# A change to a kernel

A Trainium2 kernel in Tile for eight cores. Each change is traced through the code before it is run; then its result is given, and at the end why.

## The inputs

From the reference program:

~~~python
D_MODEL = 1024
BATCH = 1
SEQ = 256
DEPTH = 2
GRID_W = 64
N_MEM = 256
HEAD_DIM = 64
N_MIX_HEADS = D_MODEL // HEAD_DIM
ML_HEADS = (3 * N_MIX_HEADS) // 8
NA_HEADS = (N_MIX_HEADS - ML_HEADS) // 2
GLA_HEADS = N_MIX_HEADS - ML_HEADS - NA_HEADS
ML_DIM = ML_HEADS * HEAD_DIM
NA_DIM = NA_HEADS * HEAD_DIM
GLA_DK = HEAD_DIM // 2
GLA_KDIM = GLA_HEADS * GLA_DK
GLA_VDIM = GLA_HEADS * HEAD_DIM
D_MIX = ML_DIM + NA_DIM + GLA_VDIM
GLA_RANK = 16
GLA_TAU = 16.0
NA_KH_MAX = 8
NA_KW = 16
ML_CHUNK = 128
GLA_CHUNK = 64
X_HEADS = 4
X_HEAD_DIM = D_MODEL // X_HEADS
D_FF = ((8 * D_MODEL // 3 + 127) // 128) * 128
EPS = 1e-6
IN_SIZES = (ML_DIM, ML_DIM, ML_DIM, ML_DIM, 4 * ML_HEADS,
            NA_DIM, NA_DIM, NA_DIM,
            GLA_KDIM, GLA_KDIM, GLA_VDIM, GLA_VDIM, 2 * GLA_RANK)
IN_COLS = sum(IN_SIZES)
kernel_name = 'hybrid_mlstm_natten_gla_encoder'
~~~

The reference program's inputs, by name, type and shape, before any split over the cores:

~~~text
x: bfloat16 [1, 256, 1024]
mem: bfloat16 [1, 256, 1024]
mix_norm_g: bfloat16 [2, 1024]
w_in: bfloat16 [2, 1024, 3512]
ml_conv_w: bfloat16 [2, 3, 768]
ml_conv_b: bfloat16 [2, 768]
ml_gate_b: bfloat16 [2, 4, 6]
ml_norm_g: bfloat16 [2, 384]
na_rpb: bfloat16 [2, 5, 15, 31]
gla_a_w2: bfloat16 [2, 2, 16, 160]
gla_a_b: bfloat16 [2, 2, 160]
gla_norm_g: bfloat16 [2, 320]
w_out: bfloat16 [2, 1024, 1024]
xattn_norm_g: bfloat16 [2, 1024]
mem_norm_g: bfloat16 [2, 1024]
w_xq: bfloat16 [2, 1024, 1024]
w_xk: bfloat16 [2, 1024, 1024]
w_xv: bfloat16 [2, 1024, 1024]
w_xo: bfloat16 [2, 1024, 1024]
ffn_norm_g: bfloat16 [2, 1024]
w_up: bfloat16 [2, 1024, 5632]
ffn_conv_w: bfloat16 [2, 3, 2816]
ffn_conv_b: bfloat16 [2, 2816]
w_down: bfloat16 [2, 2816, 1024]
final_norm_g: bfloat16 [1024]
~~~

## The kernel

This version passes the check below. Parts that the changes do not touch are left out, as marked.

~~~python
import numpy as np
import ml_dtypes
import concourse.bass as bass
from concourse import mybir
ALU = mybir.AluOpType
ACT = mybir.ActivationFunctionType
AX = mybir.AxisListType
BF = mybir.dt.bfloat16
F32 = mybir.dt.float32
F16 = mybir.dt.float16
GROUPS = [list(range(8))]
ALL = ("core_a", "core_b", "hbm")
PAIR = ("core_a", "core_b")
EPS = 1e-6
NEG = -1e30
FT = [(0, 128), (128, 128), (256, 96)]
def input_shard_spec():
    return {
        "w_out": (None, None, ALL),
        "w_xq": (None, None, PAIR),
        "w_xk": (None, None, PAIR),
        "w_xv": (None, None, PAIR),
        "w_xo": (None, PAIR, None),
        "ffn_conv_w": (None, None, ALL),
        "ffn_conv_b": (None, ALL),
        "w_down": (None, ALL, None),
    }
# ... lines 28 to 46 left out
class Kernel:
    def __init__(self, tc, ins, outs, pool, ps):
        self.tc, self.nc, self.ins, self.out = tc, tc.nc, ins, outs[0]
        self.pool, self.psp = pool, ps
        self.gate = None
    def sb(self, shape, dt=BF, name=None, bufs=None, tag=None):
        kw = {} if bufs is None else {"bufs": bufs}
        return self.pool.tile(shape, dt, name=name, tag=tag or name, **kw)
    def big(self, shape, name):
        return self.pool.tile(shape, F16, name=name, tag="big", bufs=3)
    def ps(self, shape, dt=F32):
        return self.psp.tile(shape, dt, name="mm", tag="mm", bufs=6)
    def bg(self, shape, dt=F32):
        return self.psp.tile(shape, dt, name="bg", tag="bg", bufs=2)
    def load(self, out, in_):
        i = self.nc.sync.dma_start(out=out, in_=in_)
        if self.gate is not None:
            self.after(i, self.gate, mybir.DependencyClass.Sync)
    def setup(self):
        nc, ins = self.nc, self.ins
# ... lines 67 to 69 left out
        self.W = [dict(), dict()]
        W = self.W
# ... lines 72 to 94 left out
        bmr = self.sb([128, 2, 2, 4, 64], BF, "bmr")
        small = []
        def later(out, in_):
            small.append((out, in_))
# ... lines 99 to 139 left out
        self.ident = cb[:, 0:128]
# ... lines 141 to 143 left out
        self.mf = bass.AP(cb[:].tensor, cb[:, 512:640].offset, [list(cb[:].ap[0]), [0, 2], [1, 128]])
# ... lines 145 to 147 left out
        self.onesb = self.sb([128, 256], BF, "onesb")
# ... lines 149 to 168 left out
        self.onesm = self.sb([128, 1], BF, "onesm")
# ... lines 170 to 188 left out
    def consts(self):
        nc = self.nc
        cf = self.sb([128, 128], F32, "cf")
        nc.vector.tensor_copy(cf[:], self.ident)
        self.identf = cf[:]
        self.identh_t = self.sb([128, 128], F16, "identh")
        nc.gpsimd.tensor_copy(self.identh_t[:], self.ident)
        self.identh = self.identh_t[:]
    def params(self):
        nc, R, W = self.nc, self.raw, self.W
# ... lines 199 to 210 left out
        for l in range(2):
            W[l].update(nb=nb[:, 2 + l:3 + l], nbi=nb[:, l:l + 1], ng=ngf[:, l, :, :], w2=w2f[:, l, :, :], bmr=R["bmr"][:, l],
                        cw=[v1[:, 3 * l + t:3 * l + t + 1] for t in range(3)], cb=v1[:, 6 + l:7 + l])
    def params2(self, order, order2):
        nc, W = self.nc, self.W
        p = self.ps([128, 32], BF)
        self.after(nc.tensor.transpose(p[:], self.raw["rbt"][:], self.cb[0:32, 0:32]), order)
        vc = self.sb([128, 32], F32, "vc")
        self.i_vc = nc.vector.tensor_copy(vc[:], p[:])
        self.after(self.i_vc, order2)
        self.i_yt = order
        self.gown = [vc[:, i:i + 1] for i in (0, 2, 4, 1, 3, 5)]
        self.vc = vc
        for l in range(2):
            W[l]["fb"] = [vc[0:n, 14 + 8 * k + l:15 + 8 * k + l] for k, (o, n) in enumerate(FT)]
    def load_mixer(self, l):
        nc, ins, w = self.nc, self.ins, self.W[l]
# ... lines 228 to 233 left out
        tw = self.sb([128, 8, 320], BF, f"tw{l}")
# ... lines 235 to 257 left out
    def prep_mixer(self, l):
        nc, w = self.nc, self.W[l]
        bm = self.sb([128, 2, 256], BF, f"bm{l}")
        nm = self.nat
        nb = bass.AP(nm.tensor, nm.offset, [list(nm.ap[0]), [0, 8], [1, 64]])
        nc.gpsimd.tensor_tensor(out=bm[:].rearrange("p b (r c) -> p (b r) c", r=4), in0=w["bmr"].rearrange("p b r c -> p (b r) c"), in1=nb, op=ALU.add)
        w["bm"] = bm
    def load_mem(self, l, *names):
        for nm in names:
            t = self.sb([128, 8, 256], BF, f"{nm}{l}")
            self.load(t[:], self.ins[nm][l].rearrange("(k p) c -> p k c", p=128))
            self.W[l][nm] = t
            if self.small:
                self.load(*self.small.pop(0))
    def load_rest(self, l):
        nc, ins, w = self.nc, self.ins, self.W[l]
# ... lines 274 to 279 left out
        src = ins["w_out"][l]
# ... lines 281 to 292 left out
        dn = self.sb([128, 3, 1024], BF, f"dn{l}", tag="t_dn")
# ... lines 294 to 296 left out
    def prep_ffn(self, l):
        nc, w, vc = self.nc, self.W[l], self.vc
        fd = self.sb([128, 3, 3, 128], BF, f"fd{l}")
        idb = bass.AP(self.ident.tensor, self.ident.offset, [list(self.ident.ap[0]), [0, 3], [1, 128]])
        for k in range(3):
            c = vc[:, 8 + 8 * k + 3 * l:11 + 8 * k + 3 * l]
            cb = bass.AP(c.tensor, c.offset, [list(c.ap[0]), [1, 3], [0, 128]])
            i = nc.gpsimd.tensor_tensor(out=fd[:, k, :, :], in0=idb, in1=cb, op=ALU.mult)
            self.after(i, self.i_pow)
        w["fd"] = fd
    def rsqrt(self, ms, cols, name, eps=True):
        nc = self.nc
        if eps:
            m = self.sb([128, cols], F32, name + "m", bufs=2)
            nc.gpsimd.tensor_scalar(out=m[:], in0=ms, scalar1=EPS, scalar2=None, op0=ALU.add)
            ms = m[:]
        r = self.sb([128, cols], F32, name, bufs=2)
        self.i_pow = nc.gpsimd.tensor_tensor(out=r[:], in0=ms, in1=self.mhalf[:, 0:cols], op=ALU.pow)
        return r
# ... lines 316 to 326 left out
        ss = self.sb([128, 2], F32, "ss0")
# ... lines 328 to 331 left out
        hx = self.sb([128, 8, 256], F16, "hx", bufs=2)
        lo = self.sb([128, 8, 256], F16, "hxl")
# ... lines 334 to 347 left out
    def own(self):
        nc = self.nc
        h = self.sb([128, 256], F32, "hown", bufs=2)
        p = self.ps([128, 256], BF)
        for b in range(2):
            self.after(nc.tensor.transpose(p[:, b * 128:b * 128 + 128], self.x_own[:, b, :], self.ident), self.i_yt)
        self.after(nc.vector.tensor_copy(h[:], p[:]), self.i_vc)
        self.set_h(h)
    def warm(self, func, t):
        d = self.sb([1, 1], F32, "dummy", bufs=2)
        return self.nc.scalar.activation(d[:], t[0:1, 0:1], func)
    def after(self, a, b, kind=mybir.DependencyClass.NoSync):
        self.tc.add_manual_dep(a.ins if hasattr(a, "ins") else a, (b.ins if hasattr(b, "ins") else b).name, mybir.DependencyInfo(kind, mybir.DependencyReason.DATA), reason="order")
    def busy(self, rhs, n, order=None, p=None):
        p = p or self.bg([128, 256])
        for _ in range(n):
            i = self.nc.tensor.matmul(p[:, 0:rhs.shape[-1]], lhsT=self.onesb[:, 0:128], rhs=rhs, start=True, stop=True)
            if order is not None:
                self.after(i, order)
        return i
    def rbc(self, r, name="rb", ps=None):
        nc = self.nc
        d = self.sb([128, 2, 128], F32, "dg", bufs=2)
        i, c = self.identf, r[:]
        self.i_dg = nc.vector.tensor_tensor(out=d[:], in0=bass.AP(i.tensor, i.offset, [list(i.ap[0]), [0, 2], [1, 128]]), in1=bass.AP(c.tensor, c.offset, [list(c.ap[0]), [1, 2], [0, 128]]), op=ALU.mult)
        p = (ps or self.ps)([128, 256])
        self.i_rb = nc.tensor.matmul(p[:], lhsT=self.onesf, rhs=d[:].rearrange("p b f -> p (b f)"), start=True, stop=True)
        rb = self.sb([128, 256], F32, name, bufs=(2 if name == "rb" else 1))
        self.i_rbc = nc.scalar.copy(rb[:], p[:])
        return rb
    def set_h(self, h):
        nc = self.nc
        self.h = h
        self.g = self.gown[self.stage]
        self.stage += 1
        self.hg = self.sb([128, 256], F32, "hg", bufs=2)
        self.i_set = nc.vector.tensor_scalar(out=self.hg[:], in0=h[:], scalar1=self.g, scalar2=None, op0=ALU.mult)
    def gather_h(self, p, two=False, nxt=None, fill=None):
        nc, tc = self.nc, self.tc
        n = 2 if two else 1
        hb = self.sb([128, 256], F16, "hb", bufs=2)
        nc.vector.scalar_tensor_tensor(out=hb[:], in0=p[:], scalar=self.g, in1=self.hg[:], op0=ALU.mult, op1=ALU.add)
        hf = self.sb([128, 256], F32, "hown", bufs=2)
        nc.vector.tensor_tensor(out=hf[:], in0=p[:], in1=self.h[:], op=ALU.add)
        sq = self.sb([128, 256], F16, "sq", bufs=2)
        nc.scalar.activation(sq[:], hf[:], ACT.Square)
        if two:
            hl = self.sb([128, 256], F16, "hl")
            nc.vector.scalar_tensor_tensor(out=hl[:], in0=hf[:], scalar=self.g, in1=hb[:], op0=ALU.mult, op1=ALU.subtract)
        q = self.ps([128, 2])
        for b in range(2):
            i_q = nc.tensor.matmul(q[:, b:b + 1], lhsT=sq[:, b * 128:b * 128 + 128], rhs=self.onesm[:], start=True, stop=True)
        so = self.sb([128, 2], F32, "so", bufs=2)
        nc.vector.tensor_scalar(out=so[:], in0=q[:], scalar1=EPS / 8, scalar2=None, op0=ALU.add)
        if nxt is not None:
            self.warm(nxt, so)
        if fill is not None:
            self.mem_mm(fill[0], self.mark, fill[1])
        else:
            self.busy(hb[:], 14)
        hx = self.sb([128, 8, 256], F16, "hx", bufs=2)
        st = self.sb([128, 8, 2], F32, "st", bufs=2)
        dst, src = [hx, st], [hb, so]
        if two:
            lo = self.sb([128, 8, 256], F16, "hxl")
            dst.append(lo)
            src.append(hl)
        with tc.collective(replica_groups=GROUPS, shared_outs=[d[:] for d in dst], sems=len(dst)) as cc:
            inc = [cc.remote_dma_broadcast_einops(d[:], a[:], remote_sem=c, repeat="R p f -> S p R f") for d, a, c in zip(dst, src, cc.sems)]
            for d, c, i in zip(dst, cc.sems, inc):
                cc.wait_inc(c, i, acquire=[d[:]])
        self.set_h(hf)
        ss = self.sb([128, 2], F32, "ss", bufs=2)
        nc.vector.tensor_reduce(out=ss[:], in_=st[:].rearrange("p r b -> p b r"), axis=AX.X, op=ALU.add)
        r = self.rsqrt(ss[:], 2, "r", eps=False)
        return ((hx, lo) if two else (hx,)), r
    def alltoall(self, src, f, fill=None):
        if fill is None:
            self.busy(src[:, 7, :], 12)
        else:
            self.mem_mm(1, fill, "0")
        dst = self.big([128, 8, f], f"rcv{f}")
        with self.tc.collective(replica_groups=GROUPS, shared_outs=[dst[:]], sems=1) as cc:
            (r1,) = cc.sems
            i1 = cc.remote_dma_broadcast_einops(dst[:], src[:], remote_sem=r1, rearrange="R p S f -> S p R f")
            cc.wait_inc(r1, i1, acquire=[dst[:]])
        return dst
    def mixer(self, l, hx, r):
        nc, w, tc = self.nc, self.W[l], self.tc
        precise = l == 0
        DT = F32 if precise else F16
        identd = self.identf if precise else self.identh
        xp, vt, vn = self.xpad[0], self.v[l], self.vn
        nh = len(hx)
        def feat(wt, m, nh=nh, order=None):
            p = self.ps([128, 256])
            for k in range(8):
                for a in range(nh):
                    i = nc.tensor.matmul(p[0:m, :], lhsT=wt[:, k, :], rhs=hx[a][:, k, :], start=(k == 0 and a == 0), stop=(k == 7 and a == nh - 1))
                    if order is not None:
                        self.after(i, order)
                        order = None
                    self.mark = i
            return p
        p_q2 = feat(w["fq2"], 100, order=self.i_rb if l == 0 else None)
        if l == 1:
            self.gate = self.mark
            self.load_mem(1, "w_xv")
            self.load_rest(1)
            self.gate = None
        p_q1 = feat(w["fq1"], 128)
        rb = self.rb0 if l == 0 else self.rbc(r)
        i = nc.gpsimd.tensor_copy(w["fk2"][:, :, 32:64], w["fk2"][:, :, 0:32])
        if l == 0:
            i_k2 = i
        else:
            p_k2 = feat(w["fk2"], 64, order=self.i_rb)
        rr2 = self.sb([128, 4], F32, "rr2")
        nc.vector.tensor_tensor(out=rr2[:, 0:2], in0=r[:], in1=r[:], op=ALU.mult)
# ... lines 467 to 469 left out
        if l == 0:
            self.params()
            self.after(i_k2, self.i_w2)
        zi = self.ps([128, 2, 256])
        for i in range(2):
            if l == 1 and i == 0:
                i_k2 = self.mark
            i_zi = nc.tensor.matmul(zi[:, i, :], lhsT=w["w2"][64:100, i, :], rhs=ga[64:100, :], start=True, stop=True)
            if l == 1:
                self.after(i_zi, i_k2)
        sz = self.sb([128, 256], F32, "sz")
        i_sz = nc.scalar.activation(sz[0:97, :], zi[0:97, 0, :], ACT.Softplus, scale=-1.0, bias=w["nb"][0:97, :])
        P = self.sb([128, 256], F32, "P")
        nc.vector.tensor_tensor_scan(out=P[0:97, :], data0=self.onesf_t[0:97, :], data1=sz[0:97, :], initial=0.0, op0=ALU.mult, op1=ALU.add)
        R = slice(64, 97)
        cn = self.sb([128, 1], F32, "cn")
        nc.vector.scalar_tensor_tensor(out=cn[R, :], in0=P[R, 255:256], scalar=self.sgn[R, 1:2], in1=w["nbi"][R, :], op0=ALU.mult, op1=ALU.add)
        nc.vector.tensor_tensor(out=P[96:97, :], in0=P[96:97, :], in1=sz[96:97, :], op=ALU.subtract)
        A = self.sb([128, 256], F32, "A")
        nc.vector.scalar_tensor_tensor(out=A[R, :], in0=P[R, :], scalar=self.sgn[R, 0:1], in1=zi[R, 1, :], op0=ALU.mult, op1=ALU.add)
        M = self.Mt
        nc.vector.tensor_tensor_scan(out=M[64:65, :], data0=self.zf[64:65, :], data1=A[64:65, :], initial=cn[64:65, :], op0=ALU.add, op1=ALU.max)
        nc.vector.tensor_tensor_scan(out=M[96:97, ::-1], data0=self.zf[96:97, :], data1=A[96:97, ::-1], initial=cn[96:97, :], op0=ALU.add, op1=ALU.max)
        nc.vector.tensor_tensor(out=xp[:, 1:257], in0=p_q1[:], in1=rb[:], op=ALU.mult)
        cv = self.sb([128, 256], F32, "cv")
        nc.vector.tensor_scalar(out=cv[:], in0=xp[:, 0:256], scalar1=w["cw"][0], scalar2=w["cb"], op0=ALU.mult, op1=ALU.add)
        for t in (1, 2):
            nc.vector.scalar_tensor_tensor(out=cv[:], in0=xp[:, t:t + 256], scalar=w["cw"][t], in1=cv[:], op0=ALU.mult, op1=ALU.add)
        th = self.sb([128, 256], F32, "th")
        self.after(nc.scalar.activation(th[:], cv[:], ACT.Tanh, scale=0.5), i_sz)
        qk = self.sb([64, 2, 256], DT, "qk")
        for i in range(2):
            h = slice(64 * i, 64 * i + 64)
            nc.vector.scalar_tensor_tensor(out=qk[:, i, :], in0=th[h, :], scalar=1.0, in1=cv[h, :], op0=ALU.add, op1=ALU.mult)
        if l == 0:
            p_k2 = feat(w["fk2"], 64, order=i_zi)
        p_k1 = feat(w["fk1"], 128, 1)
        xn = self.sb([64, 2, 256], F16, "xn")
        og = self.sb([128, 2, 2, 64], F32, "og")
        for b in range(2):
            p = self.ps([128, 320])
            for k in range(8):
                for a in range(nh):
                    n = 320 if a == 0 else 256
                    self.mark = nc.tensor.matmul(p[:, 0:n], lhsT=hx[a][:, k, b * 128:b * 128 + 128], rhs=w["tw"][:, k, 0:n], start=(k == 0 and a == 0), stop=(k == 7 and a == nh - 1))
            nc.scalar.activation(vt[:, b, 0, 0:64], p[:, 0:64], ACT.Copy, scale=r[:, b:b + 1])
            nc.scalar.activation(vt[:, b, 1, 0:64], p[:, 64:128], ACT.Copy, scale=rr2[:, b:b + 1])
            nc.scalar.activation(vn[:, b, 0:64], p[:, 256:320], ACT.Copy, scale=r[:, b:b + 1])
            nc.scalar.activation(og[:, b, :, :], p[:, 128:256].rearrange("p (t c) -> p t c", t=2), ACT.Copy, scale=r[:, b:b + 1])
        pS = self.ps([128, 2, 256])
        for j in range(2):
            nc.tensor.matmul(pS[:, j, :], lhsT=qk[:, 1, j * 128:j * 128 + 128], rhs=qk[:, 0, :], start=True, stop=True)
        pA = self.ps([128, 2, 2, 33])
        for b in range(2):
            nc.tensor.transpose(pA[:, 0, b, :], A[R, b * 128:b * 128 + 128], self.identf[R, R])
        av = self.sb([128, 2, 2], F32, "av")
        nc.vector.tensor_copy(av[:], pA[:, 0, :, 0:33:32])
        pm = []
        for d in range(2):
            p = self.ps([128, 3, 128])
            inv = self.invf if d == 0 else self.invb
            order = (0, 1, 1) if d == 0 else (0, 0, 1)
            for c, i in enumerate(order):
                if c != 1:
                    nc.tensor.matmul(p[:, c, :], lhsT=self.ident, rhs=inv, start=True, stop=False)
                i_pm = nc.tensor.matmul(p[:, c, :], lhsT=self.selrow[d][:], rhs=M[:, i * 128:i * 128 + 128], start=(c == 1), stop=True)
            pm.append(p)
        fl = self.sb([128, 256], F32, "fl")
        nc.vector.scalar_tensor_tensor(out=fl[R, :], in0=P[R, :], scalar=self.sgn[R, 0:1], in1=M[R, :], op0=ALU.mult, op1=ALU.subtract)
        nc.scalar.activation(fl[R, :], fl[R, :], ACT.Exp, bias=w["nbi"][R, :])
        e = self.sb([128, 2, 3, 128], F32, "e", tag="e")
        s = self.sb([128, 2, 3, 128], DT, "s")
        parts = [(0, 0, 0, 2), (0, 1, 2, 3), (1, 0, 0, 1), (1, 1, 1, 3)]
        for d, j, c0, c1 in parts:
            i_e = nc.scalar.activation(e[:, d, c0:c1, :], pm[d][:, c0:c1, :], ACT.Exp, scale=-1.0, bias=av[:, j, d:d + 1])
            i0 = 128 if (d == 0 and j == 1) else 0
            i1 = 128 if (d == 1 and j == 0) else 256
            nc.vector.scalar_tensor_tensor(out=s[:, d, c0:c1, :], in0=pS[:, j, i0:i1].rearrange("p (a f) -> p a f", f=128), scalar=1.0 / 32, in1=e[:, d, c0:c1, :], op0=ALU.mult, op1=ALU.mult)
        if l == 0:
            self.mem_prep(i_pm, i_e)
        nc.vector.tensor_tensor(out=P[32:64, :], in0=P[32:64, :], in1=sz[32:64, :], op=ALU.subtract)
        dm = self.sb([64, 1], F32, "dm")
        nc.vector.tensor_tensor(out=dm[:], in0=P[0:64, 192:193], in1=P[0:64, 64:65], op=ALU.subtract)
        Y = self.sb([64, 2, 128], F32, "Y")
        for b in range(2):
            nc.vector.tensor_scalar(out=Y[:, b, :], in0=P[0:64, b * 128:b * 128 + 128], scalar1=P[0:64, 64 + b * 128:65 + b * 128], scalar2=None, op0=ALU.subtract)
        eq = self.sb([64, 256], F32, "eq")
        ek = self.sb([64, 256], F32, "ek")
        nc.scalar.activation(ek[:], Y[:].rearrange("p b f -> p (b f)"), ACT.Exp, scale=self.sg[:, 1:2])
        nc.scalar.activation(eq[:], Y[:].rearrange("p b f -> p (b f)"), ACT.Exp, scale=self.sg[:, 0:1])
        cx = self.sb([64, 1], F32, "cx")
        nc.scalar.activation(cx[:], dm[:], ACT.Exp, scale=-1.0 / 16)
        qd = self.sb([64, 256], DT, "qd")
        kd = self.sb([64, 256], DT, "kd")
# ... lines 564 to 609 left out
        def ngb(i):
            a = w["ng"][:, i, :]
            return bass.AP(a.tensor, a.offset, [list(a.ap[0]), [0, 2], [1, 64]])
# ... lines 613 to 615 left out
        dn = self.sb([128, 2, 2], F32, "dn")
# ... lines 617 to 634 left out
        sq = self.sb([128, 2, 2, 64], F32, "hsq")
        ss = self.sb([128, 4], F32, "hss")
# ... lines 637 to 660 left out
        self.pk = self.bg([128, 256])
# ... lines 662 to 667 left out
        src, dst = [], []
# ... lines 669 to 678 left out
                dst.append(self.sb([n, 8, 256], F16, f"gl{i}", tag="mf" if i == 0 else "hxl"))
        with tc.collective(replica_groups=GROUPS, shared_outs=[d[:] for d in dst], sems=len(dst)) as cc:
            inc = [cc.remote_dma_broadcast_einops(d[:], a[:], remote_sem=c, repeat="R p f -> S p R f") for d, a, c in zip(dst, src, cc.sems)]
            for d, c, i in zip(dst, cc.sems, inc):
                cc.wait_inc(c, i, acquire=[d[:]])
        if l == 0:
            self.mem_scale(0, i_yl, 6)
# ... lines 686 to 693 left out
        mm = []
# ... lines 695 to 702 left out
        return p
    def mem_stats(self, order):
        nc = self.nc
        junk = self.big([128, 1024], "junk")
        ss = self.sb([128, 2], F32, "mss")
        for b in range(2):
            self.after(nc.scalar.activation(junk[:], self.mem_sb[:, b, :], ACT.Square, scale=1.0 / 32, accum_out=ss[:, b:b + 1]), order)
        self.mr = self.rsqrt(ss[:], 2, "mrr")
    def mem_prep(self, order, order2):
        nc = self.nc
        pr = self.bg([128, 24], BF)
        nc.tensor.transpose(pr[:], self.raw["ra"][:], self.cb[0:24, 0:24])
        mg = self.sb([128, 24], F32, "mg")
# ... lines 716 to 718 left out
        gl = self.sb([128, 24], F32, "mgd")
        nc.vector.tensor_tensor(out=gl[:], in0=gc[:], in1=mg[:], op=ALU.subtract)
        gh = self.sb([128, 24], F32, "mgh")
        nc.vector.tensor_tensor(out=gh[:], in0=gc[:], in1=gl[:], op=ALU.subtract)
        gl = self.sb([128, 24], F32, "mgl")
        nc.vector.tensor_tensor(out=gl[:], in0=mg[:], in1=gh[:], op=ALU.subtract)
        self.mg = (gh, gl)
        mt = self.sb([128, 8, 256], BF, "memT")
        self.mem_tr = [None, None]
        for k in range(0, 8, 4):
            p = self.bg([128, 4, 256], BF)
            for a in range(4):
                for b in range(2):
                    i = self.mem_tr[k // 4] = nc.tensor.transpose(p[:, a, b * 128:b * 128 + 128], self.mem_sb[:, b, (k + a) * 128:(k + a) * 128 + 128], self.ident)
                    self.after(i, order)
            for a in range(0, 4, 2):
                self.after(nc.scalar.copy(mt[:, k + a:k + a + 2, :], p[:, a:a + 2, :]), order2)
        self.memT = mt
    def mem_scale(self, l, gate=None, free=0):
        nc, mt = self.nc, self.memT
        mh = self.sb([128, 8, 256], F16, "mh", tag="xm")
        ml = self.sb([128, 8, 256], F16, "ml")
        for k in range(8):
            for t, g in zip((mh, ml), self.mg):
                i = nc.vector.tensor_scalar(out=t[:, k, :], in0=mt[:, k, :], scalar1=g[:, 8 + 8 * l + k:9 + 8 * l + k], scalar2=None, op0=ALU.mult)
                if gate is not None and k >= free:
                    self.after(i, gate)
        self.mhl = [mh, ml]
        if l == 0:
            self.mem_v(gate)
    def mem_v(self, gate):
        mh, ml = self.mhl
        mv = self.sb([128, 8, 256], F16, "mv")
        self.after(self.nc.vector.tensor_tensor(out=mv[:], in0=mh[:], in1=ml[:], op=ALU.add), gate)
        self.mhl.append(mv)
    def mem_mm(self, l, gate, part):
        nc, w = self.nc, self.W[l]
        mh, ml = self.mhl[0:2]
        mv = self.mhl[-1]
        def mm(*a, **k):
            i = nc.tensor.matmul(*a, **k)
            if gate is not None:
                self.after(i, gate)
        if "kT" not in w:
            w["kT"] = self.sb([128, 2, 256], F16, f"kT{l}")
            w["kL"] = self.sb([128, 2, 256], F16, f"kL{l}")
        kT, kL = w["kT"], w["kL"]
        for m in [m for m in range(2) if str(m) in part]:
            p = self.pk if m == l else self.bg([128, 256])
            for k in range(8):
                for a, t in enumerate((mh, ml)):
                    mm(p[:], lhsT=w["w_xk"][:, k, m * 128:m * 128 + 128], rhs=t[:, k, :], start=(k == 0 and a == 0), stop=(k == 7 and a == 1))
            kf = self.sb([128, 256], F32, "kf")
            nc.vector.tensor_tensor(out=kf[:], in0=p[:], in1=self.mrb[:], op=ALU.mult)
            nc.scalar.copy(kT[:, m, :], kf[:])
            nc.vector.tensor_tensor(out=kL[:, m, :], in0=kf[:], in1=kT[:, m, :], op=ALU.subtract)
        if "v" in part:
            v = self.sb([128, 2, 256], F16, f"xv{l}")
            w.update(xv=v)
        for m in range(2 if "v" in part else 0):
            p = self.bg([128, 256])
            for k in range(8):
                mm(p[:], lhsT=mv[:, k, m * 128:m * 128 + 128], rhs=w["w_xv"][:, k, :], start=(k == 0), stop=(k == 7))
            nc.scalar.activation(v[:, m, :], p[:], ACT.Copy, scale=self.mr[:, m:m + 1])
    def xattn(self, l, hx, r):
        nc, w = self.nc, self.W[l]
        nh = len(hx)
        hh = [t[:, :, bass.ds(self.half * 128, 128)] for t in hx]
        rh = self.sb([128, 1], F32, "rh")
        nc.vector.tensor_scalar(out=rh[:], in0=r[:, bass.ds(self.half, 1)], scalar1=1.0 / 16, scalar2=None, op0=ALU.mult)
        qT = self.sb([128, 2, 128], F16, "qT")
        qL = self.sb([128, 2, 128], F16, "qL")
        pq = [self.ps([128, 128]) for m in range(2)]
        for a in range(nh):
            for m in range(2):
                for k in range(8):
                    nc.tensor.matmul(pq[m][:], lhsT=w["w_xq"][:, k, m * 128:m * 128 + 128], rhs=hh[a][:, k, :], start=(k == 0 and a == 0), stop=(k == 7 and a == nh - 1))
        for m in range(2):
            p = pq[m]
            if m == 0:
                nc.vector.tensor_copy(qT[:, m, :], p[:])
            else:
                nc.scalar.copy(qT[:, m, :], p[:])
            if nh == 2:
                nc.vector.tensor_tensor(out=qL[:, m, :], in0=p[:], in1=qT[:, m, :], op=ALU.subtract)
        p = self.ps([128, 256])
        terms = [(qT, w["kT"]), (qT, w["kL"])] + ([(qL, w["kT"])] if nh == 2 else [])
        mm = [(a[:, m, :], b[:, m, :]) for a, b in terms for m in range(2)]
        for i, (a, b) in enumerate(mm):
            i_s = nc.tensor.matmul(p[:], lhsT=a, rhs=b, start=(i == 0), stop=(i == len(mm) - 1))
        i_s = self.busy(self.onesb[:], 8, i_s)
        mx = self.sb([128, 1], F32, "xmx")
        nc.vector.tensor_reduce(out=mx[:], in_=p[:], axis=AX.X, op=ALU.max)
        nc.vector.scalar_tensor_tensor(out=mx[:], in0=mx[:], scalar=-1.0, in1=rh[:], op0=ALU.mult, op1=ALU.mult)
        pe = self.sb([128, 256], F16, "xp")
        sm = self.sb([128, 1], F32, "xsm")
        nc.scalar.activation(pe[:], p[:], ACT.Exp, scale=rh[:, 0:1], bias=mx[:, 0:1], accum_out=sm[:, 0:1])
        nc.vector.reciprocal(sm[:], sm[:])
        dr = self.sb([128, 128], F16, "xdr")
        nc.vector.tensor_scalar(out=dr[:], in0=self.identh, scalar1=sm[:, 0:1], scalar2=None, op0=ALU.mult)
        pp = self.ps([128, 2, 128])
        for m in range(2):
            self.after(nc.tensor.matmul(pp[:, m, :], lhsT=pe[:, m * 128:m * 128 + 128], rhs=dr[:], start=True, stop=True), i_s)
        pT = self.sb([128, 2, 128], F16, "xpT")
        nc.vector.tensor_copy(pT[:], pp[:])
# ... lines 824 to 829 left out
        snd = self.big([128, 8, 128], "xsnd")
        for c in range(0, 8, 2):
# ... lines 832 to 835 left out
            if c % 4 == 0:
                i_x = nc.vector.tensor_copy(snd[:, c:c + 2, :], p[:])
            else:
                nc.scalar.copy(snd[:, c:c + 2, :], p[:])
        rcv = self.alltoall(snd, 128)
        if l == 0:
            self.mem_scale(1, i_x)
        p = self.ps([128, 256])
        for c in range(4):
            nc.tensor.matmul(p[:], lhsT=self.ident, rhs=rcv[:, 2 * c:2 * c + 2, :].rearrange("p a f -> p (a f)"), start=(c == 0), stop=(c == 3))
        return p
    def ffn(self, l, hx, r):
        nc, w = self.nc, self.W[l]
        rb = None
        ap = self.apad
        up, fd = w["up"], w["fd"]
        def feat(o, n):
            p = self.ps([128, 256])
            for k in range(8):
                self.mark = nc.tensor.matmul(p[0:n, :], lhsT=up[:, k, o:o + n], rhs=hx[0][:, k, :], start=(k == 0), stop=(k == 7))
            return p
        ge = self.sb([128, 3, 256], F32, "ge", tag="e")
        gg = self.sb([128, 3, 256], F32, "gg", tag="th")
        hd = self.sb([128, 3, 256], F16, "hd")
        for t, (o, n) in enumerate(FT):
            p = feat(o, n)
            if rb is None:
                rb = self.rbc(r)
                if l == 0:
                    self.gate = self.mark
                    self.load_mixer(1)
                    self.gate = None
            nc.vector.tensor_tensor(out=ap[0:n, t, 1:257], in0=p[0:n, :], in1=rb[0:n, :], op=ALU.mult)
        for t, (o, n) in enumerate(FT):
            pg = feat(352 + o, n)
            pc = self.ps([128, 256])
            for j in range(3):
                nc.tensor.matmul(pc[0:n, :], lhsT=fd[0:n, t, j, 0:n], rhs=ap[0:n, t, j:j + 256], start=(j == 0), stop=(j == 2))
            nc.scalar.activation(ge[0:n, t, :], pc[0:n, :], ACT.Gelu_apprx_tanh, bias=w["fb"][t])
            nc.vector.tensor_tensor(out=gg[0:n, t, :], in0=pg[0:n, :], in1=rb[0:n, :], op=ALU.mult)
            nc.vector.tensor_tensor(out=hd[0:n, t, :], in0=gg[0:n, t, :], in1=ge[0:n, t, :], op=ALU.mult)
        snd = self.big([128, 8, 256], "fsnd")
        for c in range(0, 8, 2):
            p = self.ps([128, 2, 256])
            for a in range(2):
                for t, (o, n) in enumerate(FT):
                    i_dn = nc.tensor.matmul(p[:, a, :], lhsT=w["dn"][0:n, t, (c + a) * 128:(c + a) * 128 + 128], rhs=hd[0:n, t, :], start=(t == 0), stop=(t == 2))
            if c % 4 == 0:
                nc.vector.tensor_copy(snd[:, c:c + 2, :], p[:])
            else:
                nc.scalar.copy(snd[:, c:c + 2, :], p[:])
        rcv = self.alltoall(snd, 256, i_dn if l == 0 else None)
        p = self.ps([128, 256])
        for c in range(8):
            self.mark = nc.tensor.matmul(p[:], lhsT=self.ident, rhs=rcv[:, c, :], start=(c == 0), stop=(c == 7))
        return p
    def finish(self, pu):
        nc, tc = self.nc, self.tc
        hg = self.sb([128, 256], F16, "hb", bufs=2)
        nc.vector.scalar_tensor_tensor(out=hg[:], in0=pu[:], scalar=self.g, in1=self.hg[:], op0=ALU.mult, op1=ALU.add)
        hf = self.sb([128, 256], F32, "hown", bufs=2)
        nc.vector.tensor_tensor(out=hf[:], in0=pu[:], in1=self.h[:], op=ALU.add)
        sq = self.sb([128, 256], F16, "sq", bufs=2)
        nc.scalar.activation(sq[:], hf[:], ACT.Square)
        p = self.ps([128, 2])
        for b in range(2):
            nc.tensor.matmul(p[:, b:b + 1], lhsT=sq[:, b * 128:b * 128 + 128], rhs=self.onesm[:], start=True, stop=True)
        so = self.sb([128, 2], F32, "so", bufs=2)
        nc.vector.tensor_scalar(out=so[:], in0=p[:], scalar1=EPS / 8, scalar2=None, op0=ALU.add)
        pt = self.ps([128, 2, 128], F16)
        for b in range(2):
            nc.tensor.transpose(pt[:, b, :], hg[:, b * 128:b * 128 + 128], self.identh)
        ht = self.sb([128, 2, 128], F16, "ht")
        nc.vector.tensor_copy(ht[:], pt[:])
        full = self.sb([128, 8, 256], F16, "hx", bufs=2)
        st = self.sb([128, 8, 2], F32, "st", bufs=2)
        with tc.collective(replica_groups=GROUPS, shared_outs=[full[:], st[:]], sems=2) as cc:
            r1, r2 = cc.sems
            i2 = cc.remote_dma_broadcast_einops(st[:], so[:], remote_sem=r2, repeat="R p f -> S p R f")
            i1 = cc.remote_dma_broadcast_einops(full[:], ht[:].rearrange("p b f -> p (b f)"), remote_sem=r1, repeat="R p f -> S p R f")
            cc.wait_inc(r2, i2, acquire=[st[:]])
            cc.wait_inc(r1, i1, acquire=[full[:]])
        ss = self.sb([128, 2], F32, "ss", bufs=2)
        nc.vector.tensor_reduce(out=ss[:], in_=st[:].rearrange("p r b -> p b r"), axis=AX.X, op=ALU.add)
        r = self.rsqrt(ss[:], 2, "r", eps=False)
        o = self.sb([128, 2, 8, 128], BF, "o", tag="xm")
        fv = full[:].rearrange("p r (b f) -> p b r f", b=2)
        for b in range(2):
            if b:
                nc.vector.tensor_scalar(out=o[:, b, :, :], in0=fv[:, b, :, :], scalar1=r[:, b:b + 1], scalar2=None, op0=ALU.mult)
            else:
                nc.scalar.activation(o[:, b, :, :], fv[:, b, :, :], ACT.Copy, scale=r[:, b:b + 1])
            nc.sync.dma_start(out=self.out[0, b * 128:b * 128 + 128, :], in_=o[:, b, :, :].rearrange("p r f -> p (r f)"))
    def run(self):
        self.setup()
        self.consts()
        hx, r = self.start()
        for l in range(2):
            p = self.mixer(l, hx, r)
            hx, r = self.gather_h(p, two=(l == 0), fill=(l, "v"))
            p = self.xattn(l, hx, r)
            self.prep_ffn(l)
            hx, r = self.gather_h(p, nxt=ACT.Gelu_apprx_tanh)
            if l == 0:
                self.mem_v(self.i_set)
            p = self.ffn(l, hx, r)
            if l == 0:
                hx, r = self.gather_h(p, nxt=ACT.Softplus, fill=None)
                self.prep_mixer(1)
        self.finish(p)
def kernel(tc, ins, outs):
    with tc.sbuf_pool(name="sbuf", bufs=1) as pool, tc.psum_pool(name="psum", bufs=8) as ps:
        Kernel(tc, ins, outs, pool, ps).run()
~~~

## The check

Each version is built for the chip and then run in the instruction-level simulator with its race detector on. The run must end, and the outputs must be finite and agree with the reference within bounds. A version can fail by a data race, a semaphore race, a deadlock, NaN or inf, wrong values, a read of memory that it has not written, or a refusal by the build. The simulator fills memory that was never written with NaN and refuses most reads of bytes that still belong to an earlier tile. Tile gives a tile its slot at its first write; tiles of one tag take their slots in the order in which the code first writes them, while other ready work may be reordered; a deadlock over slots is found when the kernel is built.

## Change 1, to the kernel above

~~~diff
--- before.py
+++ after.py
@@ -398,7 +398,7 @@
         for b in range(2):
             i_q = nc.tensor.matmul(q[:, b:b + 1], lhsT=sq[:, b * 128:b * 128 + 128], rhs=self.onesm[:], start=True, stop=True)
         so = self.sb([128, 2], F32, "so", bufs=2)
-        nc.vector.tensor_scalar(out=so[:], in0=q[:], scalar1=EPS / 8, scalar2=None, op0=ALU.add)
+        self.i_so = nc.vector.tensor_scalar(out=so[:], in0=q[:], scalar1=EPS / 8, scalar2=None, op0=ALU.add)
         if nxt is not None:
             self.warm(nxt, so)
         if fill is not None:
@@ -421,11 +421,37 @@
         nc.vector.tensor_reduce(out=ss[:], in_=st[:].rearrange("p r b -> p b r"), axis=AX.X, op=ALU.add)
         r = self.rsqrt(ss[:], 2, "r", eps=False)
         return ((hx, lo) if two else (hx,)), r
-    def alltoall(self, src, f, fill=None):
-        if fill is None:
-            self.busy(src[:, 7, :], 12)
-        else:
-            self.mem_mm(1, fill, "0")
+    def gather_halves(self, ps, nxt):
+        nc, tc = self.nc, self.tc
+        hf = self.sb([128, 256], F32, "hown", bufs=2)
+        sq = self.sb([128, 256], F16, "sq", bufs=2)
+        q = self.ps([128, 2])
+        so = self.sb([128, 2], F32, "so", bufs=2)
+        hb = [self.sb([128, 128], F16, f"hbh{b}") for b in range(2)]
+        for b in range(2):
+            f = slice(128 * b, 128 * b + 128)
+            nc.vector.scalar_tensor_tensor(out=hb[b][:], in0=ps[b][:], scalar=self.g, in1=self.hg[:, f], op0=ALU.mult, op1=ALU.add)
+            nc.vector.tensor_tensor(out=hf[:, f], in0=ps[b][:], in1=self.h[:, f], op=ALU.add)
+            nc.scalar.activation(sq[:, f], hf[:, f], ACT.Square)
+            nc.tensor.matmul(q[:, b:b + 1], lhsT=sq[:, f], rhs=self.onesm[:], start=True, stop=True)
+        nc.vector.tensor_scalar(out=so[:], in0=q[:], scalar1=EPS / 8, scalar2=None, op0=ALU.add)
+        self.warm(nxt, so)
+        self.busy(self.onesb[:], 12, self.mark)
+        hx = self.sb([128, 2, 8, 128], F16, "hx", bufs=2)
+        st = self.sb([128, 8, 2], F32, "st", bufs=2)
+        with tc.collective(replica_groups=GROUPS, shared_outs=[hx[:], st[:]], sems=2) as cc:
+            r1, r2 = cc.sems
+            i1 = sum(cc.remote_dma_broadcast_einops(hx[:, b], hb[b][:], remote_sem=r1, repeat="R p f -> S p R f") for b in range(2))
+            i2 = cc.remote_dma_broadcast_einops(st[:], so[:], remote_sem=r2, repeat="R p f -> S p R f")
+            cc.wait_inc(r1, i1, acquire=[hx[:]])
+            cc.wait_inc(r2, i2, acquire=[st[:]])
+        self.set_h(hf)
+        ss = self.sb([128, 2], F32, "ss", bufs=2)
+        nc.vector.tensor_reduce(out=ss[:], in_=st[:].rearrange("p r b -> p b r"), axis=AX.X, op=ALU.add)
+        r = self.rsqrt(ss[:], 2, "r", eps=False)
+        return (hx[:],), r
+    def alltoall(self, src, f):
+        self.busy(src[:, 7, :], 12)
         dst = self.big([128, 8, f], f"rcv{f}")
         with self.tc.collective(replica_groups=GROUPS, shared_outs=[dst[:]], sems=1) as cc:
             (r1,) = cc.sems
@@ -439,11 +465,13 @@
         identd = self.identf if precise else self.identh
         xp, vt, vn = self.xpad[0], self.v[l], self.vn
         nh = len(hx)
+        if l == 0:
+            hx = [t[:].rearrange("p k (b f) -> p b k f", b=2) for t in hx]
         def feat(wt, m, nh=nh, order=None):
             p = self.ps([128, 256])
             for k in range(8):
                 for a in range(nh):
-                    i = nc.tensor.matmul(p[0:m, :], lhsT=wt[:, k, :], rhs=hx[a][:, k, :], start=(k == 0 and a == 0), stop=(k == 7 and a == nh - 1))
+                    i = nc.tensor.matmul(p[0:m, :], lhsT=wt[:, k, :], rhs=hx[a][:, :, k, :], start=(k == 0 and a == 0), stop=(k == 7 and a == nh - 1))
                     if order is not None:
                         self.after(i, order)
                         order = None
@@ -511,7 +539,7 @@
             for k in range(8):
                 for a in range(nh):
                     n = 320 if a == 0 else 256
-                    self.mark = nc.tensor.matmul(p[:, 0:n], lhsT=hx[a][:, k, b * 128:b * 128 + 128], rhs=w["tw"][:, k, 0:n], start=(k == 0 and a == 0), stop=(k == 7 and a == nh - 1))
+                    self.mark = nc.tensor.matmul(p[:, 0:n], lhsT=hx[a][:, b, k, :], rhs=w["tw"][:, k, 0:n], start=(k == 0 and a == 0), stop=(k == 7 and a == nh - 1))
             nc.scalar.activation(vt[:, b, 0, 0:64], p[:, 0:64], ACT.Copy, scale=r[:, b:b + 1])
             nc.scalar.activation(vt[:, b, 1, 0:64], p[:, 64:128], ACT.Copy, scale=rr2[:, b:b + 1])
             nc.scalar.activation(vn[:, b, 0:64], p[:, 256:320], ACT.Copy, scale=r[:, b:b + 1])
@@ -751,6 +779,25 @@
         mv = self.sb([128, 8, 256], F16, "mv")
         self.after(self.nc.vector.tensor_tensor(out=mv[:], in0=mh[:], in1=ml[:], op=ALU.add), gate)
         self.mhl.append(mv)
+    def mem_k(self, l, m, p=None):
+        nc, w = self.nc, self.W[l]
+        if "kT" not in w:
+            w["kT"] = self.sb([128, 2, 256], F16, f"kT{l}")
+            w["kL"] = self.sb([128, 2, 256], F16, f"kL{l}")
+        kT, kL = w["kT"], w["kL"]
+        p = p or self.bg([128, 256])
+        def run(lo, hi, order):
+            for k in range(lo, hi):
+                for a, t in enumerate(self.mhl[0:2]):
+                    i = nc.tensor.matmul(p[:], lhsT=w["w_xk"][:, k, m * 128:m * 128 + 128], rhs=t[:, k, :], start=(k == 0 and a == 0), stop=(k == 7 and a == 1))
+                    self.after(i, order)
+            if hi == 8:
+                kf = self.sb([128, 256], F32, "kf")
+                nc.vector.tensor_tensor(out=kf[:], in0=p[:], in1=self.mrb[:], op=ALU.mult)
+                nc.scalar.copy(kT[:, m, :], kf[:])
+                nc.vector.tensor_tensor(out=kL[:, m, :], in0=kf[:], in1=kT[:, m, :], op=ALU.subtract)
+            return i
+        return run
     def mem_mm(self, l, gate, part):
         nc, w = self.nc, self.W[l]
         mh, ml = self.mhl[0:2]
@@ -759,19 +806,8 @@
             i = nc.tensor.matmul(*a, **k)
             if gate is not None:
                 self.after(i, gate)
-        if "kT" not in w:
-            w["kT"] = self.sb([128, 2, 256], F16, f"kT{l}")
-            w["kL"] = self.sb([128, 2, 256], F16, f"kL{l}")
-        kT, kL = w["kT"], w["kL"]
         for m in [m for m in range(2) if str(m) in part]:
-            p = self.pk if m == l else self.bg([128, 256])
-            for k in range(8):
-                for a, t in enumerate((mh, ml)):
-                    mm(p[:], lhsT=w["w_xk"][:, k, m * 128:m * 128 + 128], rhs=t[:, k, :], start=(k == 0 and a == 0), stop=(k == 7 and a == 1))
-            kf = self.sb([128, 256], F32, "kf")
-            nc.vector.tensor_tensor(out=kf[:], in0=p[:], in1=self.mrb[:], op=ALU.mult)
-            nc.scalar.copy(kT[:, m, :], kf[:])
-            nc.vector.tensor_tensor(out=kL[:, m, :], in0=kf[:], in1=kT[:, m, :], op=ALU.subtract)
+            self.mem_k(l, m, self.pk if m == l else None)(0, 8, gate)
         if "v" in part:
             v = self.sb([128, 2, 256], F16, f"xv{l}")
             w.update(xv=v)
@@ -874,58 +910,73 @@
             nc.scalar.activation(ge[0:n, t, :], pc[0:n, :], ACT.Gelu_apprx_tanh, bias=w["fb"][t])
             nc.vector.tensor_tensor(out=gg[0:n, t, :], in0=pg[0:n, :], in1=rb[0:n, :], op=ALU.mult)
             nc.vector.tensor_tensor(out=hd[0:n, t, :], in0=gg[0:n, t, :], in1=ge[0:n, t, :], op=ALU.mult)
-        snd = self.big([128, 8, 256], "fsnd")
-        for c in range(0, 8, 2):
-            p = self.ps([128, 2, 256])
-            for a in range(2):
-                for t, (o, n) in enumerate(FT):
-                    i_dn = nc.tensor.matmul(p[:, a, :], lhsT=w["dn"][0:n, t, (c + a) * 128:(c + a) * 128 + 128], rhs=hd[0:n, t, :], start=(t == 0), stop=(t == 2))
-            if c % 4 == 0:
-                nc.vector.tensor_copy(snd[:, c:c + 2, :], p[:])
-            else:
-                nc.scalar.copy(snd[:, c:c + 2, :], p[:])
-        rcv = self.alltoall(snd, 256, i_dn if l == 0 else None)
-        p = self.ps([128, 256])
-        for c in range(8):
-            self.mark = nc.tensor.matmul(p[:], lhsT=self.ident, rhs=rcv[:, c, :], start=(c == 0), stop=(c == 7))
-        return p
-    def finish(self, pu):
+        snd = [self.sb([128, 8, 128], F16, f"fsnd{b}", tag=("xm", "hxl")[b]) for b in range(2)]
+        rcv = [self.sb([128, 8, 128], F16, f"frcv{b}", tag=("s", "bmr")[b]) for b in range(2)]
+        for b in range(2):
+            for c in range(0, 8, 2):
+                p = self.ps([128, 2, 128])
+                for a in range(2):
+                    for t, (o, n) in enumerate(FT):
+                        i_dn = nc.tensor.matmul(p[:, a, :], lhsT=w["dn"][0:n, t, (c + a) * 128:(c + a) * 128 + 128], rhs=hd[0:n, t, b * 128:b * 128 + 128], start=(t == 0), stop=(t == 2))
+                if c % 4 == 0:
+                    nc.vector.tensor_copy(snd[b][:, c:c + 2, :], p[:])
+                else:
+                    nc.scalar.copy(snd[b][:, c:c + 2, :], p[:])
+        with self.tc.collective(replica_groups=GROUPS, shared_outs=[t[:] for t in rcv], sems=2) as cc:
+            inc = [cc.remote_dma_broadcast_einops(d[:], t[:], remote_sem=c, rearrange="R p S f -> S p R f") for d, t, c in zip(rcv, snd, cc.sems)]
+            for d, c, i in zip(rcv, cc.sems, inc):
+                cc.wait_inc(c, i, acquire=[d[:]])
+        out = []
+        if l == 0:
+            fill = self.mem_k(1, 0)
+        else:
+            fill = lambda lo, hi, order: self.busy(self.onesb[:], 4, order, self.pk)
+            self.pk = self.bg([128, 256])
+        order = i_dn
+        for b in range(2):
+            order = fill(4 * b, 4 * b + 4, order)
+            p = self.ps([128, 128])
+            for c in range(8):
+                i = nc.tensor.matmul(p[:], lhsT=self.ident, rhs=rcv[b][:, c, :], start=(c == 0), stop=(c == 7))
+                self.after(i, order)
+            order = i
+            out.append(p)
+        self.mark = order
+        return out
+    def finish(self, ps):
         nc, tc = self.nc, self.tc
-        hg = self.sb([128, 256], F16, "hb", bufs=2)
-        nc.vector.scalar_tensor_tensor(out=hg[:], in0=pu[:], scalar=self.g, in1=self.hg[:], op0=ALU.mult, op1=ALU.add)
-        hf = self.sb([128, 256], F32, "hown", bufs=2)
-        nc.vector.tensor_tensor(out=hf[:], in0=pu[:], in1=self.h[:], op=ALU.add)
-        sq = self.sb([128, 256], F16, "sq", bufs=2)
-        nc.scalar.activation(sq[:], hf[:], ACT.Square)
-        p = self.ps([128, 2])
-        for b in range(2):
-            nc.tensor.matmul(p[:, b:b + 1], lhsT=sq[:, b * 128:b * 128 + 128], rhs=self.onesm[:], start=True, stop=True)
-        so = self.sb([128, 2], F32, "so", bufs=2)
-        nc.vector.tensor_scalar(out=so[:], in0=p[:], scalar1=EPS / 8, scalar2=None, op0=ALU.add)
-        pt = self.ps([128, 2, 128], F16)
-        for b in range(2):
-            nc.tensor.transpose(pt[:, b, :], hg[:, b * 128:b * 128 + 128], self.identh)
-        ht = self.sb([128, 2, 128], F16, "ht")
-        nc.vector.tensor_copy(ht[:], pt[:])
-        full = self.sb([128, 8, 256], F16, "hx", bufs=2)
-        st = self.sb([128, 8, 2], F32, "st", bufs=2)
-        with tc.collective(replica_groups=GROUPS, shared_outs=[full[:], st[:]], sems=2) as cc:
-            r1, r2 = cc.sems
-            i2 = cc.remote_dma_broadcast_einops(st[:], so[:], remote_sem=r2, repeat="R p f -> S p R f")
-            i1 = cc.remote_dma_broadcast_einops(full[:], ht[:].rearrange("p b f -> p (b f)"), remote_sem=r1, repeat="R p f -> S p R f")
-            cc.wait_inc(r2, i2, acquire=[st[:]])
-            cc.wait_inc(r1, i1, acquire=[full[:]])
-        ss = self.sb([128, 2], F32, "ss", bufs=2)
-        nc.vector.tensor_reduce(out=ss[:], in_=st[:].rearrange("p r b -> p b r"), axis=AX.X, op=ALU.add)
-        r = self.rsqrt(ss[:], 2, "r", eps=False)
-        o = self.sb([128, 2, 8, 128], BF, "o", tag="xm")
-        fv = full[:].rearrange("p r (b f) -> p b r f", b=2)
-        for b in range(2):
-            if b:
-                nc.vector.tensor_scalar(out=o[:, b, :, :], in0=fv[:, b, :, :], scalar1=r[:, b:b + 1], scalar2=None, op0=ALU.mult)
-            else:
-                nc.scalar.activation(o[:, b, :, :], fv[:, b, :, :], ACT.Copy, scale=r[:, b:b + 1])
-            nc.sync.dma_start(out=self.out[0, b * 128:b * 128 + 128, :], in_=o[:, b, :, :].rearrange("p r f -> p (r f)"))
+        src, dst = [], []
+        for b in range(2):
+            f = slice(128 * b, 128 * b + 128)
+            hf = self.sb([128, 128], F32, f"hfo{b}")
+            nc.vector.tensor_tensor(out=hf[:], in0=ps[b][:], in1=self.h[:, f], op=ALU.add)
+            hg = self.sb([128, 128], F16, f"hbh{b}")
+            nc.vector.scalar_tensor_tensor(out=hg[:], in0=ps[b][:], scalar=self.g, in1=self.hg[:, f], op0=ALU.mult, op1=ALU.add)
+            sq = self.sb([128, 128], F16, f"sqo{b}")
+            nc.scalar.activation(sq[:], hf[:], ACT.Square)
+            pt = self.ps([128, 128], F16)
+            nc.tensor.transpose(pt[:], hg[:], self.identh)
+            p = self.ps([128, 1])
+            nc.tensor.matmul(p[:], lhsT=sq[:], rhs=self.onesm[:], start=True, stop=True)
+            ht = self.sb([128, 128], F16, f"ht{b}")
+            nc.vector.tensor_copy(ht[:], pt[:])
+            so = self.sb([128, 1], F32, f"sto{b}")
+            nc.vector.tensor_scalar(out=so[:], in0=p[:], scalar1=EPS / 8, scalar2=None, op0=ALU.add)
+            src += [ht, so]
+            dst += [self.sb([128, 8, 128], F16, f"fin{b}", tag=("s", "bmr")[b]), self.sb([128, 8, 1], F32, f"sti{b}")]
+        with tc.collective(replica_groups=GROUPS, shared_outs=[d[:] for d in dst], sems=4) as cc:
+            inc = [cc.remote_dma_broadcast_einops(d[:], t[:], remote_sem=c, repeat="R p f -> S p R f") for d, t, c in zip(dst, src, cc.sems)]
+            for d, c, i in zip(dst, cc.sems, inc):
+                cc.wait_inc(c, i, acquire=[d[:]])
+        for b in range(2):
+            full, st = dst[2 * b:2 * b + 2]
+            ss = self.sb([128, 1], F32, f"sso{b}")
+            nc.vector.tensor_reduce(out=ss[:], in_=st[:].rearrange("p r b -> p b r"), axis=AX.X, op=ALU.add)
+            r = self.rsqrt(ss[:], 1, f"ro{b}", eps=False)
+            o = self.sb([128, 8, 128], BF, f"o{b}", tag=("xm", "hxl")[b])
+            nc.vector.tensor_scalar(out=o[:, 0:5, :], in0=full[:, 0:5, :], scalar1=r[:, 0:1], scalar2=None, op0=ALU.mult)
+            nc.scalar.activation(o[:, 5:8, :], full[:, 5:8, :], ACT.Copy, scale=r[:, 0:1])
+            nc.sync.dma_start(out=self.out[0, b * 128:b * 128 + 128, :], in_=o[:].rearrange("p r f -> p (r f)"))
     def run(self):
         self.setup()
         self.consts()
@@ -937,10 +988,10 @@
             self.prep_ffn(l)
             hx, r = self.gather_h(p, nxt=ACT.Gelu_apprx_tanh)
             if l == 0:
-                self.mem_v(self.i_set)
+                self.mem_v(self.i_so)
             p = self.ffn(l, hx, r)
             if l == 0:
-                hx, r = self.gather_h(p, nxt=ACT.Softplus, fill=None)
+                hx, r = self.gather_halves(p, ACT.Softplus)
                 self.prep_mixer(1)
         self.finish(p)
 def kernel(tc, ins, outs):
~~~

### Trace

1. The hunks in order.
 - `gather_h`: the `so` write is now kept as `self.i_so`.
 - New `gather_halves`: tags hown, sq, so, hbh0, hbh1, hx, st, ss; one collective with two semaphores, two broadcasts on `r1`.
 - `alltoall`: loses `fill`.
 - `mixer`: `hx` is indexed `[p, b, k, f]` in `feat` and in the `tw` loop.
 - `mem_k`: a closure holding the key matmuls taken out of `mem_mm`, split by k.
 - `ffn`: `fsnd0/1` on tags xm and hxl, `frcv0/1` on tags s and bmr, one collective with two semaphores, and `mem_k(1, 0)` run in two parts, one before and one between the half sums.
 - `finish`: per-half tiles, four semaphores, `fin0/1` on s and bmr, `o0/o1` on xm and hxl.
 - `run`: `mem_v(self.i_so)` and `gather_halves(p, ACT.Softplus)`.

2. `mixer` views. For l=0, `t[:].rearrange("p k (b f) -> p b k f", b=2)` has element steps 128, 256, 1. Slice `[:, :, k, :]` reads k*256 + b*128 + f, the same 256 columns in order as before. For l=1 the tile is `[128, 2, 8, 128]` and k=7, b=1 starts at 1024 + 896 = 1920, ending at 2047, inside 2048. The lhsT `[:, b, k, :]` is 128 wide in both layers. The operand counts agree: 256 moving columns into 256 PSUM columns, 1 KiB, within one bank.

3. `gather_halves` semaphores. Does one wait cover both halves? `i1` is the sum of both returned increments, and `cc.wait_inc(r1, i1, acquire=[hx[:]])` waits for the total. A partial count identifies no half, but nothing uses a half before the whole. `hbh0` and `hbh1` are separate tiles, each written before its send. `so` is written after both columns of `q`. These orders close.

4. `gather_halves` statistics. `q[:, 0:1]` and `q[:, 1:2]` are single matmuls with `start=True`. The Trainium skill's PSUM page says the first-matmul flag clears bits over the bank, not data, so the second leaves column 0 intact. `self.g` and `self.hg` come from the last `set_h`. The inputs `ps[b]` are `[128, 128]`, matching `self.hg[:, f]`.

5. `mem_k` arithmetic. `run(0, 4)` issues k=0..3 for two operands with start at k=0, a=0. `run(4, 8)` issues k=4..7 with stop at k=7, a=1. The group stays open in a `bg` tile while the identity sums use `mm` tiles, in other banks, so no first-matmul flag reaches it. `kf`, `kT`, `kL` follow only when `hi == 8`. The sum is the former one.

6. Which tiles does `mem_k(1, 0)` read in `ffn(0)`? It takes `self.mhl[0:2]`. `xattn(0)` calls `self.mem_scale(1, i_x)`, which makes `mh = self.sb([128, 8, 256], F16, "mh", tag="xm")` and `ml`, and sets `self.mhl = [mh, ml]`. `mem_v(self.i_so)` then appends `mv` at index 2. So indices 0 and 1 are the layer-1 `mh` and `ml`, and `mh` sits in tag xm.

7. How many slots does xm have? `sb` is called without `bufs`, and the pool is `tc.sbuf_pool(name="sbuf", bufs=1)`, so one slot by the printed lines. `fsnd0` in `ffn(0)` is also tag xm, from `tag=("xm", "hxl")[b]`. Its first write is `nc.vector.tensor_copy(snd[b][:, c:c + 2, :], p[:])` at b=0, c=0, coming in code order after `mh`'s write. That write therefore waits for the last reader of `mh`.

8. Who reads `mh` last? In `ffn(0)`, `fill(0, 4, i_dn)` reads k=0..3 and `fill(4, 8, order)` reads k=4..7. At b=1, `order` is the last identity matmul on `rcv[0]`, because the loop sets `order = i`. `self.after(i, order)` in `run` places the reads of k=4..7 behind that matmul on TensorE.

9. Can that matmul run without `fsnd0`? It reads `rcv[0]`, which the collective fills from `snd[0]` of the cores, this one and its peers. Every core runs the same code, so every core's send needs its own `fsnd0` written. The chain is: write `fsnd0` → needs `mh` released → needs the reads of k=4..7 → needs the sum over `rcv[0]` → needs `fsnd0` sent. It is closed.

10. Does reordering of ready work break it? The edge from the k=4..7 matmuls to the `rcv[0]` sum is explicit, so they cannot be hoisted. The first half is stuck too: `fill(0, 4, i_dn)` waits for the last down matmul. The eight `p` tiles of the down loop share six `mm` slots, so the seventh needs the first evacuated by the copy into `fsnd0`. A second, independent cycle exists.

11. Could the order `i_dn` alone have been harmless in the earlier code? There, the send buffer was `self.big([128, 8, 256], "fsnd")`, tag big, with three slots, and `mem_mm(1, i_dn, "0")` read `mh` without contending for the send buffer's slot. The move to xm is what makes the tie.

12. Tag hxl for `fsnd1`. The prior holder is `lo` or a `gl` tile of layer 0, whose readers are in `mixer(0)` or `xattn(0)`, all before `ffn(0)`. No reader follows, so no tie here.

13. Tag bmr for `frcv1`. `bmr` is 2*2*4*64*2 = 2048 bytes per partition, and `frcv1` is 8*128*2 = 2048. `prep_mixer(1)` reads `w["bmr"]` and is coded after `ffn(0)` and `gather_halves`. Does that block? It is a GpSimd add on `bmr` and `self.nat` into a fresh `bm1`; none of its operands comes from `ffn(0)`, so it may be scheduled early. A delay rather than a proven cycle.

14. Tag s for `frcv0`: layer 0's `s` is 2*3*128*4 = 3072 bytes, read only in `mixer(0)`, so it is free by then. `finish` reuses s, bmr, xm and hxl after all layer-1 readers. Its transposes write F16 from F16, as the PSUM page allows, and no GpSimd instruction there touches PSUM.

15. Weighing. Views, sums and semaphore totals hold. The xm slot is certain on every schedule: `fsnd0` needs `mh` freed, and `mh` is freed only after a matmul ordered behind data that `fsnd0` must send. An unprinted tile on xm with more buffers is the only doubt. The forecast is a deadlock over slots, expected to be found at build, ahead of any numeric fault.

Verdict before the run: it deadlocks (chance of passing: 4 in 100).

### Result

The version deadlocked.

~~~text
concourse.bass_interp.DeadlockException: Deadlock detected!
Tile fsnd0_1157 (needed by I-1168, InstTensorCopy from kernel.py::922) is waiting for a slot of tag 'xm' of pool 'sbuf' (bufs=1); all of that tag's slots are held by mh_978.
If the tiles on a line above must be live at the same time, raise bufs= for their tag or give some of them another tag.
Core 0, ins I-1227, InstRemoteDMABroadcastHostgenTriggerAnt from kernel.py::926 deadlocked waiting for instruction I-1168, InstTensorCopy from kernel.py::922 to complete in instruction I-1227
Core 0, ins I-1227, InstRemoteDMABroadcastHostgenTriggerAnt from kernel.py::926 deadlocked waiting for instruction I-1192, InstTensorCopy from kernel.py::924 to complete in instruction I-1227
Core 0, ins I-1227, InstRemoteDMABroadcastHostgenTriggerAnt from kernel.py::926 deadlocked waiting for instruction I-1176, InstTensorCopy from kernel.py::924 to complete in instruction I-1227
Core 0, ins I-1227, InstRemoteDMABroadcastHostgenTriggerAnt from kernel.py::926 deadlocked waiting for instruction I-1184, InstTensorCopy from kernel.py::922 to complete in instruction I-1227
Core 0, ins I-1228, InstRemoteDMABroadcastHostgenTriggerAnt from kernel.py::926 deadlocked waiting for instruction I-1227, InstRemoteDMABroadcastHostgenTriggerAnt from kernel.py::926 to start in instruction I-1228
Core 0, ins I-1229, InstRemoteWaitInc from kernel.py::928 deadlocked waiting for instruction I-1227, InstRemoteDMABroadcastHostgenTriggerAnt from kernel.py::926 to complete in instruction I-1229
Core 0, ins I-1229, InstRemoteWaitInc from kernel.py::928 deadlocked waiting for instruction I-1228, InstRemoteDMABroadcastHostgenTriggerAnt from kernel.py::926 to start in instruction I-1229
Core 0, ins I-1230, InstRemoteWaitInc from kernel.py::928 deadlocked waiting for instr
~~~

## Trying a fix

Steps 6 to 9 found this: `fsnd0_1157`, needed by I-1168 at line 922, waits for the one `xm` slot, held by `mh_978`. The send needs storage apart from `mh`; tag `big`, which held the former `fsnd`, supplies it and keeps the fill. The message is cut after I-1230.

~~~diff
--- before.py
+++ after.py
@@ -911,5 +911,5 @@
             nc.vector.tensor_tensor(out=gg[0:n, t, :], in0=pg[0:n, :], in1=rb[0:n, :], op=ALU.mult)
             nc.vector.tensor_tensor(out=hd[0:n, t, :], in0=gg[0:n, t, :], in1=ge[0:n, t, :], op=ALU.mult)
-        snd = [self.sb([128, 8, 128], F16, f"fsnd{b}", tag=("xm", "hxl")[b]) for b in range(2)]
+        snd = [self.big([128, 8, 128], "fsnd0"), self.sb([128, 8, 128], F16, "fsnd1", tag="hxl")]
         rcv = [self.sb([128, 8, 128], F16, f"frcv{b}", tag=("s", "bmr")[b]) for b in range(2)]
         for b in range(2):
~~~

`fsnd0` no longer waits for `mh`, so the down copies, the send and the split key sums can proceed in turn. `big` has three slots, and 2048 bytes per partition equals `xsnd`, so it should add no space. The main risk is `frcv1` on `bmr`, whose last printed reader is the later-coded `prep_mixer(1)`; that add depends on nothing from `ffn(0)` and can run early. Left-out lines remain a smaller doubt. Chance of passing: 84 in 100.

The patched version passed the check.

The pass bears out the forecast: `fsnd0` in `big` breaks the cycle, and `frcv1` on `bmr` makes none. This cures the fault, adds no order and gives up neither the split nor the fill. The version fits, as the space estimate had it. Every changed line was tested in this one run, simulated and not on a chip. No other printed place needs mending.

## Why change 1 failed

Tag `xm` has one slot (`bufs=1`), so a tile's first write there needs every use of the earlier holder done, later-coded uses included. The one slot comes from the pool's line, and its taking at the first write from the slot rule of the check. A use ordered behind data that the new tile must send can never be done first.

Before the change, `fsnd` stood in tag `big` with three slots, and `mem_mm(1, fill, "0")` waited only on `i_dn`, ahead of any received data.

On a chip. The build stops while the instructions are being ordered, so no program exists and nothing reaches a chip.

The trace in hindsight. The forecast was right. Steps 6 to 9 decided it, with the true cause.

Step 10 is false: "A second, independent cycle exists." The four b=0 tiles hold four of six `mm` slots; the four b=1 tiles are copied to `fsnd1` and can pass through the other two. So the last down matmul, and `fill(0, 4, i_dn)` behind it, are not stuck. The message agrees: it names copies that the first send waits for, and none for the second.

Step 8 is incomplete: `xattn(1)` also reads `kT[:, 1, :]`, which `mem_k(1, 0)` does not make, so a later read of `mh` likely stands in left-out `mixer` lines. That would lengthen the hold.

Step 12 leaned partly on left-out `gl` readers. The result settles step 15's doubt: `bufs=1`. The patched version settles step 13's question: it keeps `frcv1` on `bmr`, with `prep_mixer(1)` coded later, and passes.

To carry over. When a send buffer is moved to a one-slot tag, list the later readers of the tile already there. If any reader is ordered behind the data that this send delivers, the slot can never be freed.
